# A change to a kernel

A Trainium2 kernel in raw Bass. Each change is traced through the code before it is run; then its result is given, and at the end why.

## The inputs

From the reference program:

~~~python
D_MODEL = 1024
BATCH = 1
SEQ = 256
DEPTH = 2
CHUNK = 64
Q_BLOCK = 128
MLA_HEADS = 8
MLA_NOPE = 64
MLA_ROPE = 32
MLA_V = 64
Q_LORA = 384
KV_LORA = 256
ROPE_THETA = 10000.0
SB_HEADS = 8
SB_DIM = 64
C_HEADS = 16
C_DIM = 64
LEFT_CHUNKS = 8
BAND = (LEFT_CHUNKS + 1) * CHUNK
REL_CLIP = 256
D_FF = -(-8 * D_MODEL // (3 * 256)) * 256
EVEN_IN = Q_LORA + KV_LORA + MLA_ROPE + 3 * SB_HEADS * SB_DIM
MIX_EVEN = MLA_HEADS * MLA_V + SB_HEADS * SB_DIM
MIX_ODD = C_HEADS * C_DIM
N_EVEN = (DEPTH + 1) // 2
N_ODD = DEPTH // 2
RMS_EPS = 1e-6
DEPTH_2 = 1
N_META = 16
D_CONV = D_MODEL
CONV_WIDTH = 31
N_HEADS = 8
HEAD_DIM = 128
N_KV_HEADS = 2
N_IDX_HEADS = 8
IDX_DIM = 64
TOPK_MAX = 256
D_FF_2 = 2816
FFN_CONV_WIDTH = 3
EPS = 1e-6
META_BONUS = 1e30
COLS = (
    2 * D_CONV,
    N_HEADS * HEAD_DIM,
    N_KV_HEADS * HEAD_DIM,
    N_KV_HEADS * HEAD_DIM,
    N_IDX_HEADS * IDX_DIM,
    IDX_DIM,
    N_IDX_HEADS,
    2 * D_MODEL,
)
D_IN_PROJ = sum(COLS)
def setup_inputs(seed=0):
    out = dict(first_inputs(seed))
    for name, value in second_inputs(seed + 1).items():
        if name != "x":
            out[name + "_2"] = value
    return out
def setup_inputs(seed=0):
    import zlib
    import numpy as np
    out = dict(_drawn_inputs(seed))
    spreads = {}
    factors = {'ev_g_cq': 5.797,
     'ev_g_ckv': 4.306,
     'od_rel_bias': 9.857,
     'conv_ln_g_2': 2.795,
     'conv_ln_b_2': 8.0,
     'conv_dw_b_2': 8.0,
     'ffn_dw_b_2': 8.0}
    for name, (base, spread) in spreads.items():
        noise = np.random.default_rng([zlib.crc32(name.encode()), seed]).standard_normal(out[name].shape)
        drawn = base * np.exp(spread * noise) if base else spread * noise
        out[name] = __import__('jax').numpy.asarray(drawn.astype(out[name].dtype))
    for name, factor in factors.items():
        out[name] = (out[name] * factor).astype(out[name].dtype)
    return out
~~~

## The kernel

This version passes the check below. Parts that the changes do not touch are left out, as marked.

~~~python
from contextlib import ExitStack
import numpy as np
import concourse.bass as bass
from concourse import mybir
F32 = mybir.dt.float32
F32R = mybir.dt.float32r
BF16 = mybir.dt.bfloat16
ACT = mybir.ActivationFunctionType
ALU = mybir.AluOpType
AX = mybir.AxisListType.X
P = 128
SEQ, D, META = 256, 1024, 16
T1, T2 = SEQ, SEQ + META
KT = D // P
DFF = 2816
FT = DFF // P
UC = 256
UNIT = KT * UC
RING, AHEAD, RAW = 4, 2, 4
EPS = 1e-6
MLA_H, NOPE, ROPE_D, VD = 8, 64, 32, 64
QL, KVL = 384, 256
SB_H, C_H, HD = 8, 16, 64
DH, KVH, IH, ID = 128, 2, 8, 64
TOPK = min(256, T2 // 4)
CONV_W, CHUNK = 31, 64
NEG, LOWEST, BONUS = -1e30, -3e38, 1e30
DOWN_KT = [(0, 6), (6, 6), (12, 5), (17, 5)]
# ... lines 29 to 35 left out
GAINS = {}
for _name, _rows in (("mix", 16), ("ffn", 16), ("final", 8), ("cq", 3), ("ckv", 2), ("mix2", 8),
                     ("ln_g", 8), ("ln_b", 8), ("dw_b", 8), ("ffn2", 8), ("final2", 8)):
    GAINS[_name] = (sum(r for _, r in GAINS.values()), _rows)
GAIN_ROWS = sum(r for _, r in GAINS.values())
def shape_constants():
# ... lines 42 to 48 left out
    def tables(dim, n):
        half = dim // 2
        inv = np.float32(10000.0) ** (-np.arange(0, dim, 2, dtype=np.float32) / np.float32(dim))
        ang = np.arange(n, dtype=np.float32)[:, None] * inv[None, :].astype(np.float32)
        rows = (np.arange(P) % dim) % half
# ... lines 54 to 64 left out
    where, at = {}, 0
    for name, a in parts.items():
        where[name] = (at, a.shape[1])
# ... lines 68 to 73 left out
class Phase:
    def __init__(self, plan, units, body, group=1, dmas=None, peel=0, pairs=4, widths=None, first=0):
        self.u0, self.units, self.body, self.group = plan["units"], units, body, group
        self.turns, self.rest = divmod(units, body)
        self.peel, self.pairs, self.first = peel, pairs, first
        self.groups = body // group
        self.used = list(plan["used"])
        self.dmas = dmas or [1] * units
        self.widths = widths or [UNIT] * units
        plan["units"] += units
        for n, d in enumerate(self.dmas):
            plan["loads"][(self.u0 + n) % RAW] += 16 * d
        for n in range(units // group):
            plan["used"][n % self.groups % pairs] += 1
        self.used_after = list(plan["used"])
        plan["phases"].append(self)
    def steps(self, eng):
        looped = self.turns - self.peel if self.turns - self.peel - self.first > 1 else 0
        for i in range(self.first if looped else 0):
            for k in range(self.body):
                yield i, k
        if looped:
            with eng.Fori(self.first, looped) as i:
                for k in range(self.body):
                    yield i, k
        for i in range(looped, self.turns):
            for k in range(self.body):
                yield i, k
        for k in range(self.rest):
            yield self.turns, k
    def unit(self, i, k):
        return i * self.body + (self.u0 + k)
    def pair(self, k):
        return k // self.group % self.groups % self.pairs
    def used_before(self, i, k):
        per_turn = max(1, self.groups // self.pairs)
        return i * per_turn + (self.used[self.pair(k)] + k // self.group % self.groups // self.pairs)
def build(nc, x, ev_w_in, ev_g_cq, ev_w_uq, ev_g_ckv, ev_w_ukv, ev_w_out, od_w_qkv, od_rel_bias,
# ... lines 112 to 114 left out
          final_norm_g_2, constants, where, out, debug=None):
    ctx = ExitStack()
    sems = {}
    def sem(name):
        if name not in sems:
            sems[name] = ctx.enter_context(nc.semaphore(name))
        return sems[name]
    def sb(name, shape, dt=F32, scope=None):
        return (scope or ctx).enter_context(nc.sbuf_tensor(name, shape, dt))
    raw = [sb(f"raw{s}", [P, UNIT]) for s in range(RAW)]
    w_hi = [sb(f"w_hi{s}", [P, UNIT], F32R) for s in range(RING)]
    w_lo = [sb(f"w_lo{s}", [P, UNIT], F32R) for s in range(RING)]
    h = sb("h", [P, KT, T2])
    u_hi = sb("u_hi", [P, KT, T2], F32R)
    u_lo = sb("u_lo", [P, KT, T2], F32R)
    work = sb("work", [P, KT, T2])
    const = sb("const", [P, constants.shape[1]])
    masks = sb("masks", [P, 4, P], BF16)
    gains = sb("gains", [P, GAIN_ROWS])
    ffn_dw = sb("ffn_dw", [P, 2, 2 * FT * 2])
    conv_w = sb("conv_w", [P, KT, CONV_W])
# ... lines 136 to 138 left out
    rstd_tok = sb("rstd_tok", [P, 2])
    def c(name):
        at, n = where[name]
        return const[:, at:at + n]
    ident, wide_ones = c("ident"), c("ones")
    ones = wide_ones[:, 0:P]
    ident_b, chunk_b, before_b, seen_b = (masks[:, n, :] for n in range(4))
    with ExitStack() as s:
        x_rows = sb("x_rows", [P, 2, D], scope=s)
        meta_rows = sb("meta_rows", [META, D], scope=s)
        x_stat = sb("x_stat", [P, 3, 2], scope=s)
        x_diag = sb("x_diag", [P, 2, P], scope=s)
        gain_rows = sb("gain_rows", [GAIN_ROWS, P], scope=s)
        dw_rows = sb("dw_rows", [2 * 2 * FT, 2, P], scope=s)
        conv_rows = sb("conv_rows", [CONV_W, D], scope=s)
    with ExitStack() as s:
        with ExitStack() as t:
            lat_hi = sb("lat_hi", [P, 5, T1], F32R, scope=t)
            lat_lo = sb("lat_lo", [P, 5, T1], F32R, scope=t)
        p1 = sb("p1", [P, 2, 512], scope=s)
        pt1 = sb("pt1", [P, 2, 1024], scope=s)
        stat1 = sb("stat1", [P, 4, 4, 3], scope=s)
        k_rope = sb("k_rope", [P, T1], scope=s)
# ... lines 162 to 220 left out
    o1 = o3 = work[:].rearrange("p a b -> p (a b)")[:, 0:2 * D].rearrange("p (b d) -> p b d", b=2)
# ... lines 222 to 226 left out
    above, equal = dots(0), dots(1)
    def biased_ap(e, b):
        return biased[:, e % 2, chk.cols[b]:chk.cols[b] + (b + 1) * P]
    ps = ctx.enter_context(nc.psum_tensor("ps", [P, 8, 512], F32))
    def paired(t):
        return t.rearrange("p (j t) n -> p j t n", t=2)
# ... lines 233 to 239 stand in the diff
    ph_down0 = Phase(plan, 16, 8, group=4, widths=DOWN_WIDTHS)
    ph_qk = Phase(plan, 8, 4, first=1)
    ph_v = Phase(plan, 4, 4)
    ph_out1 = Phase(plan, 4, 4, pairs=3)
    ph_ffn1 = Phase(plan, 2 * DFF // UC, 4, first=1)
    ph_down1 = Phase(plan, 16, 8, group=4, widths=DOWN_WIDTHS)
    ph_conv = Phase(plan, 8, 8, pairs=2)
    ph_idx = Phase(plan, 3, 3, dmas=[3, 1, 1], widths=[KT * (2 * ID + IH), UNIT, UNIT], pairs=2)
    ph_proj = Phase(plan, 6, 6, pairs=2)
    ph_gate = Phase(plan, 5, 5, pairs=2)
    ph_gate_b = Phase(plan, 3, 3, pairs=1)
# ... lines 251 to 256 left out
    landed, widths, count = [], [], [0] * RAW
    for ph in plan["phases"]:
# ... lines 259 to 262 left out
    raw_landed = [sem(f"raw_landed{n}") for n in range(RAW)]
    hi_done, lo_done, unit_done = sem("hi_done"), sem("lo_done"), sem("unit_done")
# ... lines 265 to 272 left out
        turns = range(ph.turns - ph.peel)
        return i, t, max(widths[t + j * ph.body] for j in turns)
    def split_hi(ph, i, k):
        if (u := split_unit(ph, i, k)) is None:
            return
# ... lines 278 to 298 stand in the diff
    def norm_act(name, src, nk, cols, dim, split=None):
        n = cols.stop - cols.start
        for kt in range(nk):
            square(src(kt), kt, n)
        norm_finish_act(name, nk, cols, dim, split)
    def norm_finish_act(name, nk, cols, dim, split=None):
        one, at, _ = norm_at[name]
        n = cols.stop - cols.start
        nc.scalar.wait_ge(sem("ss_done"), one + 1)
        nc.scalar.activation(log_ms[:, 0:n], ps[:, 7, 0:n], ACT.Ln, scale=1.0 / dim,
# ... lines 309 to 314 left out
    def norm_round_act(at, nk, n, hi):
        for kt in range(nk):
            nc.scalar.wait_ge(sem("un_done"), at + kt + 1)
            nc.scalar.activation(hi(kt), work[:, kt, 0:n], ACT.Copy).then_inc(sem("xh_done"), 1)
    def norm_pe(name, nk, n):
        at = norm_at[name][2]
        for kt in range(nk):
            nc.tensor.wait_ge(sem("sq_done"), at + kt + 1)
            mm = nc.tensor.matmul(ps[:, 7, 0:n], ones, work[:, kt, 0:n], start=kt == 0,
                                  stop=kt == nk - 1)
        mm.then_inc(sem("ss_done"), 1)
# ... lines 326 to 330 left out
    def fold_squares(name, n):
        for j in (1, 2, 3) if name in LATE else (1, 2):
            nc.gpsimd.wait_ge(sem("sq_done"), norm_at[name][2] + 2 * j + 2)
            wait(nc.gpsimd, sem("sq_folded"), folded[name] + j - 1)
            first = paired(work)[:, 0, :, 0:n]
            nc.gpsimd.tensor_tensor(first, first, paired(work)[:, j, :, 0:n], ALU.add).then_inc(sem("sq_folded"), 1)
    def square_sums(name, n):
# ... lines 338 to 344 left out
        mm.then_inc(sem("ss_done"), 1)
# ... lines 346 to 349 left out
        mm.then_inc(sem("ss_done"), 1)
    def late_roots(name):
        one = norm_at[name][0]
        nc.scalar.wait_ge(sem("ss_done"), one + 1)
# ... lines 354 to 357 left out
    split_at = {}
    for name, nk in (("mix0", KT), ("cq", 3), ("ckv", 2), ("o0", KT), ("ffn0", KT), ("mix1", KT),
                     ("o1", KT), ("ffn1", KT), ("mix2", KT), ("o2", KT), ("ln", KT),
                     ("merge", KT), ("ffn2", KT)):
        split_at[name] = xl_total[0]
        xl_total[0] += nk
    def norm_dve(name, src, gain, nk, n, split=None, into=None, roots=None):
        one = norm_at[name][0]
        g0 = GAINS[gain[0]][0] + gain[1]
        def lo(kt):
            nc.vector.wait_ge(sem("xh_done"), split_at[name] + kt + 1)
            nc.vector.tensor_tensor(split[1](kt), work[:, kt, 0:n], split[0](kt).bitcast(F32),
                                    ALU.subtract).then_inc(sem("xl_done"), 1)
        nc.vector.wait_ge(sem("rstd_done"), one + 1)
        for kt in range(nk):
            dst = work[:, kt, 0:n] if into is None else into(kt)
            nc.vector.scalar_tensor_tensor(out=dst, in0=src(kt), scalar=gains[:, g0 + kt:g0 + kt + 1],
                                           in1=rstd[:, 0:n] if roots is None else roots, op0=ALU.mult,
                                           op1=ALU.mult)\
                .then_inc(sem("un_done"), 1)
            if split is not None and kt >= 1:
                lo(kt - 1)
        if split is not None:
            lo(nk - 1)
    def u_h(n):
        return lambda kt: u_hi[:, kt, 0:n]
    def u_l(n):
        return lambda kt: u_lo[:, kt, 0:n]
    C1, C2, CF = slice(META, T2), slice(0, T2), slice(META - 2, T2)
    NF = CF.stop - CF.start
    def h_at(cols):
        return lambda kt: h[:, kt, cols]
    def product(out_ap, pairs, start=True, stop=True):
        for n, (a_h, a_l, b_h, b_l) in enumerate(pairs):
            nc.tensor.matmul(out_ap, a_h, b_h, start=start and n == 0, stop=False)
            nc.tensor.matmul(out_ap, a_h, b_l, start=False, stop=False)
            mm = nc.tensor.matmul(out_ap, a_l, b_h, start=False, stop=stop and n == len(pairs) - 1)
        return mm
    def feature_tile(out_ap, s, nk, n, col, xh, xl, x0=0, start=True, stop=True):
        hi, lo = pw(w_hi[s], nk, n), pw(w_lo[s], nk, n)
        return product(out_ap, [(hi[:, kt, col:col + P], lo[:, kt, col:col + P], xh(x0 + kt), xl(x0 + kt))
                                for kt in range(nk)], start, stop)
    def token_tile(out_ap, s, nk, n, cols, xh, xl, x0=0):
        hi, lo = pw(w_hi[s], nk, n), pw(w_lo[s], nk, n)
        return product(out_ap, [(xh(x0 + kt), xl(x0 + kt), hi[:, kt, cols], lo[:, kt, cols])
                                for kt in range(nk)])
    def begin_unit(ph, i, k):
        s = (ph.u0 + k) % RING
        nc.tensor.wait_ge(lo_done, ph.unit(i, k) + 1)
# ... lines 407 to 409 left out
    def by_tokens(ph, i, k):
# ... lines 411 to 414 left out
        mm.then_inc(unit_done, 1)
    def two_tiles(ph, i, k, n, xh, xl, ready=None):
        s, p = begin_unit(ph, i, k)
        outs = [ps[:, 2 * p + t, 0:n] for t in range(2)]
        if ready is None:
            for t in range(2):
                mm = feature_tile(outs[t], s, KT, UC, t * P, xh, xl)
        else:
            hi, lo = pw(w_hi[s], KT, UC), pw(w_lo[s], KT, UC)
            for kt in range(KT):
                nc.tensor.wait_ge(sem("xl_done"), split_at[ready] + kt + 1)
                for t in range(2):
                    cols = slice(t * P, (t + 1) * P)
                    mm = product(outs[t], [(hi[:, kt, cols], lo[:, kt, cols], xh(kt), xl(kt))],
                                 kt == 0, kt == KT - 1)
        mm.then_inc(unit_done, 1)
    def down_unit(name, ph, i, k):
        s, p = begin_unit(ph, i, k)
        k0, nk = DOWN_KT[k % 4]
        if k < 4:
            nc.tensor.wait_ge(sem("ffn_lo"), 2 + FFN[name] + (k0 + nk + 1) // 2)
        for t in range(2):
# ... lines 437 to 442 stand in the diff
    class Attention:
        def __init__(self, name, heads, blocks, dv, banks, bufs, o, lag=1, pe_lag=None, out_lag=None, act_out=False):
            self.soft = {"mla": 0, "chunk": MLA_H, "dsa": MLA_H + C_H}.get(name)
            self.base, self.turns, self.blocks, self.dv, self.lag = ATT[name], heads // 4, blocks, dv, lag
            self.heads = heads
# ... lines 448 to 452 left out
            self.cols, at = [], 0
# ... lines 454 to 482 left out
        def S(self, e, b):
            _, nq, keys = self.blocks[b]
            return ps[0:nq, self.s_banks[e % len(self.s_banks)],
                      self.cols[b]:self.cols[b] + sum(n for _, n in keys)]
        def P(self, e, b, key=None):
            _, nq, keys = self.blocks[b]
            at = self.cols[b] + (0 if key is None else sum(n for _, n in keys[:key]))
            n = sum(n for _, n in keys) if key is None else keys[key][1]
            return self.p[0:nq, e % 2, at:at + n]
        def pt_ps(self, e, b, key):
            _, nq, keys = self.blocks[b]
            bank, at = self.tcols[b][key]
            return ps[0:keys[key][1], self.pt_banks[e % len(self.pt_banks)][bank], at:at + nq]
        def PT(self, e, b, key):
            _, nq, keys = self.blocks[b]
            bank, at = self.tcols[b][key]
# ... lines 499 to 556 left out
        def act(self, scale, src, between=None):
# ... lines 558 to 599 left out
        def dve(self, scale, src, before=None, between=None):
# ... lines 601 to 625 left out
    def pad_heads(att, q, q_dst, extra=None):
        for i, e in att.steps(nc.gpsimd):
# ... lines 628 to 630 left out
            rows = slice(64 * (e % 2), 64 * (e % 2) + 64)
# ... lines 632 to 641 left out
        _, nq, keys = att.blocks[b]
# ... lines 643 to 686 left out
    Q_ROPES = [(0, 4), (4, 8), (8, 10)]
# ... lines 688 to 694 left out
        for js, bank in turn_groups(n):
# ... lines 696 to 700 left out
    def turn_act(first, n, hi, skip=0):
        for js, bank in turn_groups(n):
            nc.scalar.wait_ge(sem("turned"), first + js[-1] + 1)
            nc.scalar.activation(tiles_ap(hi, js, n - skip), bank.rearrange("p (t n) -> p t n", n=n)[:, :, skip:],
                                 ACT.Copy).then_inc(sem("xh_done"), len(js))
    def turn_dve(name, n, hi, lo, skip=0):
        for js, bank in turn_groups(n):
            nc.vector.wait_ge(sem("xh_done"), split_at[name] + js[-1] + 1)
            nc.vector.tensor_tensor(tiles_ap(lo, js, n - skip), bank.rearrange("p (t n) -> p t n", n=n)[:, :, skip:],
                                    tiles_ap(hi, js, n - skip).bitcast(F32), ALU.subtract)\
                .then_inc(sem("xl_done"), len(js))
    def operands_ready(name, nk=KT):
        nc.tensor.wait_ge(sem("xl_done"), split_at[name] + nk)
    def residual_dve(ph, cols, group=1, late=None, roots=None):
# ... lines 715 to 738 left out
            .then_inc(sem("xh_done"), 1)
# ... lines 740 to 742 left out
        nc.vector.wait_ge(sem("xh_done"), j * 2 + (split_at[name] + t + 1))
        nc.vector.scalar_tensor_tensor(out=paired(u_lo)[:, j, t, 0:T1], in0=paired(h)[:, j, t, C1], scalar=gain,
                                       in1=paired(u_hi)[:, j, t, 0:T1].bitcast(F32), op0=ALU.mult, op1=ALU.subtract)\
            .then_inc(sem("xl_done"), 1)
# ... lines 747 to 751 left out
    def residual_act(ph, cols, group=1, late=None):
        n = cols.stop - cols.start
        before = 4 * [ph_out0, ph_down0, ph_out1, ph_down1, ph_merge, ph_down2].index(ph)
# ... lines 755 to 833 left out
    def column_units(w, per):
        def unit(i, k):
            if isinstance(i, int):
                return w[:, (i * per + k) * UC:(i * per + k + 1) * UC].rearrange("(k p) n -> p k n", p=P)
            whole = w.shape[1] // (per * UC)
            return w[:, 0:whole * per * UC].rearrange("(k p) (i m n) -> p k i m n", p=P, m=per, n=UC)[:, :, i, k, :]
        return unit
# ... lines 841 to 843 left out
    def begin_load(ph, i, k):
        wait(nc.sync, lo_done, ph.unit(i, k) - (RAW - 1))
        nc.sync.sem_inc(sem("slot_taken"), 1)
        s = (ph.u0 + k) % RAW
        return raw[s], raw_landed[s]
    def load(ph, i, k, src, nk=KT, n=UC):
        slot, landed_sem = begin_load(ph, i, k)
        nc.sync.dma_start(pw(slot, nk, n), src).then_inc(landed_sem, 16)
    def load_columns(ph, w):
        src = column_units(w, ph.body)
        for i, k in ph.steps(nc.sync):
            load(ph, i, k, src(i, k))
    def load_turns(ph, first, second):
        a, b = column_units(first, ph.body // 2), column_units(second, ph.body // 2)
        for i, k in ph.steps(nc.sync):
            load(ph, i, k, (a if k % 2 == 0 else b)(i, k // 2))
    def load_down(ph, w):
        src = down_units(w)
        for i, k in ph.steps(nc.sync):
            load(ph, i, k, src(i, k // 4, k % 4), nk=DOWN_KT[k % 4][1])
    block = ctx.enter_context(nc.Block())
    @block.sync
# ... lines 866 to 872 stand in the diff
                at, n = GAINS[name]
                nc.sync.dma_start(gain_rows[at:at + n, :], src.rearrange("a (r p) -> (a r) p", p=P)).then_inc(rows, 16)
            taps = ffn_dw_w_2[0]
            nc.sync.dma_start(dw_rows[:, 0, :], taps[0:2].rearrange("w (t p) -> (w t) p", p=P)).then_inc(rows, 16)
# ... lines 877 to 904 stand in the diff
            u = ev_w_uq[0].rearrange("(k p) (g a n) -> p k g a n", p=P, g=2, a=4)
            for kt in range(3):
                nc.sync.dma_start(v[:, kt, 0:256].rearrange("p (a n) -> p a n", a=4),
                                  u[:, kt, k, :, 0:NOPE]).then_inc(landed_sem, 16)
                nc.sync.dma_start(v[:, kt, 256:384].rearrange("p (a n) -> p a n", a=4),
                                  u[:, kt, k, :, NOPE:]).then_inc(landed_sem, 16)
        for k in range(2):
            slot, landed_sem = begin_load(ph_lat, 0, 2 + k)
            v = pw(slot, 2, 512)
            u = ev_w_ukv[0].rearrange("(k p) (a n) -> p k a n", p=P, a=MLA_H)
            for kt in range(2):
                nc.sync.dma_start(v[:, kt, :].rearrange("p (a n) -> p a n", a=MLA_H),
                                  u[:, kt, :, k * NOPE:(k + 1) * NOPE]).then_inc(landed_sem, 16)
# ... lines 918 to 927 left out
        slot, landed_sem = begin_load(ph_idx, 0, 0)
        v, u, at = pw(slot, KT, 2 * ID + IH), w.rearrange("(k p) n -> p k n", p=P), 2 * D + 8 * UC
        for r in range(2):
            nc.sync.dma_start(v[:, :, r * ID:(r + 1) * ID], u[:, :, at:at + ID]).then_inc(landed_sem, 16)
        nc.sync.dma_start(v[:, :, 2 * ID:], u[:, :, at + ID:at + ID + IH]).then_inc(landed_sem, 16)
# ... lines 933 to 943 left out
        for half in range(2):
            for t in range(2):
                cols = slice(half * 512, (half + 1) * 512)
                sp.wait_ge(sem(f"out_copied{t}"), half + 1)
                nc.sync.dma_start(out[0, t * P:(t + 1) * P, cols], out_rows[:, t, cols]).then_inc(sem("out_stored"), 16)
        sp.wait_ge(sem("out_stored"), 64)
    @block.gpsimd
    def _(pool):
        pool.wait_ge(sem("gains_ready"), 1)
# ... lines 953 to 958 left out
        def rope_part(i, e):
            if isinstance(i, int) and i == e == 0:
                pool.wait_ge(sem("rope_done"), 3)
            rows = slice(32 * e, 32 * e + 32)
# ... lines 963 to 982 left out
        for n in range(IH):
            e = n % 2
            rows = slice(64 * e, 64 * e + 64)
            wait(pool, sem("idx_pad"), n)
            wait(pool, sem("idx_scored"), n - 1)
            nc.gpsimd.tensor_copy(q_cur[rows, e, :], qi[rows, n // 2, :]).then_inc(sem("idx_pad"), 1)
# ... lines 989 to 993 left out
            wait(pool, sem("at_scores"), n + (dsa.base - 1))
            wait(pool, sem("pad_done"), n + dsa.base)
            nc.gpsimd.tensor_copy(q_cur[:, e % 2, :], q_d[:, n, :]).then_inc(sem("pad_done"), 1)
        fold_squares("ffn2", NF)
        fold_squares("final2", T1)
# ... lines 999 to 1006 stand in the diff
        act.wait_ge(sem("x_squared"), 1)
        act.wait_ge(sem("eps_ready"), 1)
# ... lines 1009 to 1016 stand in the diff
            p = ph_in.pair(k)
            act.wait_ge(unit_done, k + 1)
            src = pair_ap(p, T1)
            if k < 2:
                a = nc.scalar.activation(lat[:, 2 * k:2 * k + 2, :], src, ACT.Copy)
            elif k == 2:
                nc.scalar.activation(lat[:, 4, :], ps[:, 2 * p, 0:T1], ACT.Copy)
                a = nc.scalar.activation(k_rope[:], ps[:, 2 * p + 1, 0:T1], ACT.Copy)
# ... lines 1025 to 1033 left out
            cols = slice(0, T1)
# ... lines 1035 to 1040 left out
            elif k == 3:
                norm_finish_act("cq", 3, cols, QL, (lambda kt: lat_hi[:, kt, :],))
                act.wait_ge(sem("xl_done"), split_at["cq"] + 3)
# ... lines 1044 to 1047 left out
        for i, k in ph_lat.steps(act):
            split_hi(ph_lat, i, k)
            p = ph_lat.pair(k)
            act.wait_ge(unit_done, ph_lat.unit(i, k) + 1)
# ... lines 1052 to 1061 left out
        def softplus_log(n, e):
            b0 = n + (stk.base + 1)
            bank = ps[:, stk.s_banks[e], 0:stk.width]
# ... lines 1065 to 1087 left out
        residual_act(ph_out0, C1, late="ffn0")
        ffn_act("ffn0", ph_ffn0)
        act.preload_act_table_set("natural_log_exp_and_others")
        residual_act(ph_down0, C1, group=4, late="mix1")
# ... lines 1092 to 1105 left out
        residual_act(ph_out1, C1, late="ffn1")
        ffn_act("ffn1", ph_ffn1)
        act.preload_act_table_set("natural_log_exp_and_others")
        residual_act(ph_down1, C1, group=4)
        norm_finish_act("final", KT, C1, D)
        for kt in range(KT):
# ... lines 1112 to 1118 left out
            act.wait_ge(sem("xl_done"), split_at["mix2"] + KT)
# ... lines 1120 to 1191 left out
        nc.scalar.activation(log_ms[:, 0:NF], ps[:, 6, 0:NF], ACT.Ln, scale=1.0 / D, bias=eps[:]).then_inc(sem("ln_log"), 1)
        act.wait_ge(sem("ln_log"), 1)
        nc.scalar.activation(rstd[:, 0:NF], log_ms[:, 0:NF], ACT.Exp, scale=-0.5).then_inc(sem("ln_rstd"), 1)
        for kt in range(KT):
            act.wait_ge(sem("ln_scaled"), kt + 1)
            g, b = GAINS["ln_g"][0] + kt, GAINS["ln_b"][0] + kt
            nc.scalar.activation(work[:, kt, 0:NF], work[:, kt, 0:NF], ACT.Silu, scale=gains[:, g:g + 1],
                                 bias=gains[:, b:b + 1]).then_inc(sem("ln_silu"), 1)
        act.wait_ge(unit_done, ph_wo.unit(0, 3) + 1)
        for kt in range(KT):
            act.wait_ge(sem("ln_silu"), kt + 1)
            nc.scalar.activation(u_hi[:, kt, 0:NF], work[:, kt, 0:NF], ACT.Copy).then_inc(sem("xh_done"), 1)
        splits_act(ph_pw)
        act.wait_ge(unit_done, ph_pw.unit(0, 3) + 1)
        for j in range(4):
            act.wait_ge(sem("pw_added"), j + 1)
            nc.scalar.activation(paired(u_hi)[:, j, :, 0:NF], paired(work)[:, j, :, 0:NF], ACT.Copy).then_inc(sem("xh_done"), 2)
# ... lines 1209 to 1211 left out
        def f2_hi(j, s):
            act.wait_ge(sem("f2_mul"), j + 3)
            nc.scalar.activation(paired(a_hi)[:, j], act_a[:, s], ACT.Copy).then_inc(sem("ffn_hi"), 1)
        for i, k in ph_ffn2.steps(act):
# ... lines 1216 to 1219 left out
            act.wait_ge(unit_done, ph_ffn2.unit(i, k) + 1)
            act.wait_ge(sem("f2_mul"), j + 1)
            for t in range(2):
                tile = j * 2 + (t + (k % 2) * FT)
                dst = (cva if k % 2 == 0 else cvb)[:, s, t, :]
                a = nc.scalar.activation(dst, ps[:, 2 * p + t, 0:T1], ACT.Identity,
                                         scale=ffn_dw[:, 0, bass.ds(tile, 1)], bias=ffn_dw[:, 1, bass.ds(tile + 2 * FT, 1)])
            a.then_inc(sem("f2_tap0"), 1)
            if k % 2:
                first = ph_ffn2.pair(k - 1)
                act.wait_ge(pair_read[first], ph_ffn2.used_before(i, k - 1) + 1)
# ... lines 1231 to 1234 left out
        residual_act(ph_down2, C1, group=4)
        norm_finish_act("final2", KT, C1, D)
        for half in range(2):
            act.wait_ge(sem("out_turned"), half + 1)
            nc.scalar.activation(out_rows[:, 0, half * 512:(half + 1) * 512], ps[:, half, :], ACT.Copy)\
# ... lines 1240 to 1273 stand in the diff
                pe.wait_ge(sem("ln_done"), norm_at["cq"][0] + 1)
                norm_pe("ckv", 2, T1)
        operands_ready("ckv", 2)
        lh, ll = (lambda kt: lat_hi[:, kt, :]), (lambda kt: lat_lo[:, kt, :])
        for i, k in ph_lat.steps(pe):
            s, p = begin_unit(ph_lat, i, k)
# ... lines 1280 to 1283 left out
            elif k == 2:
# ... lines 1285 to 1292 left out
            mm.then_inc(unit_done, 1)
            if k in (1, 2):
                wait(pe, pair_read[ph_lat.pair(k - 1)], ph_lat.used_before(0, k - 1) + 1)
            if k == 1:
                pe.wait_ge(sem("tables_landed"), 16)
                pairs_read(pe, ph_in)
                rope_pe(c("rot32"), rope_tiles[0:2], T1, 0, [4, 5])
            elif k == 2:
                rope_pe(c("rot32"), rope_tiles[2:], T1, 2, [4, 5])
        pairs_read(pe, ph_lat)
        pe.wait_ge(sem("consts_ready"), 1)
# ... lines 1304 to 1311 left out
        for i, k in ph_qk.steps(pe):
            if i == 0 and k == 3:
                pe.wait_ge(sem("tok_copied"), 1)
            two_tiles(ph_qk, i, k, T1, uh, ul, "mix1" if i == k == 0 else None)
            if i == k == 0:
                late_sums("mix1")
            if i == 0 and k == 1:
                pe.wait_ge(sem("rstd_done"), norm_at["mix1"][0] + 1)
# ... lines 1320 to 1334 left out
        uh, ul = u_h(T2), u_l(T2)
# ... lines 1336 to 1371 left out
        for i, k in ph_gate.steps(pe):
            two_tiles(ph_gate, i, k, NF, uh_f, ul_f)
            if k < len(Q_ROPES):
                pairs_read(pe, ph_proj)
                pe.wait_ge(sem("idx_relu"), IH)
                lo, hi = Q_ROPES[k]
# ... lines 1378 to 1400 left out
        def channel_sums(j):
            pe.wait_ge(sem("conv_tap"), 2 * (CONV_W - 1) * (j + 1))
# ... lines 1403 to 1424 left out
        for j in range(KT):
            pe.wait_ge(sem("un_done"), norm_at["final2"][1] + j + 1)
            for t in range(2):
                mm = nc.tensor.transpose(ps[:, 2 * t + j // 4, (j % 4) * P:(j % 4 + 1) * P],
                                         work[:, j, t * P:(t + 1) * P], ident)
# ... lines 1430 to 1432 left out
    def _(dve):
        links = [0]
        def link(ins):
            links[0] += 1
            ins.then_inc(sem("vector_link"), 1)
# ... lines 1438 to 1468 stand in the diff
            elif k == 4:
                norm_dve("ckv", lambda kt: lat[:, 3 + kt, :], ("ckv", 0), 2, T1,
                         (lambda kt: lat_hi[:, 3 + kt, :], lambda kt: lat_lo[:, 3 + kt, :]))
        for i, k in ph_lat.steps(dve):
            split_lo(ph_lat, i, k)
            if k == 1:
                dve.wait_ge(sem("tables_landed"), 16)
                rope_dve(rope_tiles[0:2], c("cos32"), c("sin32"), T1, 0, rope_t, [4, 5])
            elif k == 2:
                rope_dve(rope_tiles[2:], c("cos32"), c("sin32"), T1, 2, rope_t, [4, 5])
        mla.dve((NOPE + ROPE_D) ** -0.5, mla.S)
        def softplus_sums(n, e):
# ... lines 1481 to 1488 left out
            for b, (_, _, keys) in enumerate(BLOCKS1):
                lo, hi = stk.cols[b], stk.cols[b] + sum(m for _, m in keys)
# ... lines 1491 to 1496 left out
            nc.vector.tensor_tensor(st[:, 4, :], z, st[:, 3, :], ALU.subtract).then_inc(sem("st_t"), 1)
# ... lines 1498 to 1509 left out
        residual_dve(ph_out0, C1, late="ffn0")
        ffn_dve("ffn0", ph_ffn0)
        residual_dve(ph_down0, C1, group=4, late="mix1", roots=rstd[:, 0:T1])
        for i, k in ph_qk.steps(dve):
            split_lo(ph_qk, i, k)
            p = ph_qk.pair(k)
            dve.wait_ge(unit_done, ph_qk.unit(i, k) + 1)
# ... lines 1517 to 1535 left out
        residual_dve(ph_out1, C1, late="ffn1")
        ffn_dve("ffn1", ph_ffn1)
        residual_dve(ph_down1, C1, group=4, roots=rstd[:, 0:T1])
# ... lines 1539 to 1542 left out
        def conv(steps):
            for _ in range(steps):
# ... lines 1545 to 1551 left out
                for tile in (2 * j, 2 * j + 1):
                    src, tap = cin[:, tile, w + CF.start:w + CF.stop], conv_w[:, tile, w:w + 1]
# ... lines 1554 to 1577 left out
        def top_round(r):
            src = acc if r == 0 else left
# ... lines 1580 to 1606 left out
                    nc.vector.tensor_tensor(acc[:, lo:hi], acc[:, lo:hi], c("seen_mask"), ALU.add)
# ... lines 1608 to 1612 left out
        for i, k in ph_gate.steps(dve):
# ... lines 1614 to 1616 left out
            if k < len(Q_ROPES):
                lo, hi = Q_ROPES[k]
                rope_dve(q_tiles[lo:hi], c("cos128"), c("sin128"), T2, 8 + lo, rope4, [4, 5, 6, 7])
        last = (TOPK - 1) % 8
        for b, lo, hi in spans:
# ... lines 1622 to 1625 left out
        for b, lo, hi in spans:
# ... lines 1627 to 1630 left out
        for b, lo, hi in spans:
# ... lines 1632 to 1636 left out
        for lo, hi in ((META, 144), (288, 416)):
            a = nc.vector.tensor_tensor(left[:, lo:hi], left[:, lo:hi], c("seen_mask"), ALU.add)
# ... lines 1639 to 1667 left out
            dve.wait_ge(sem("xh_done"), split_at["ln"] + kt + 1)
            nc.vector.tensor_tensor(u_lo[:, kt, 0:NF], work[:, kt, 0:NF], u_hi[:, kt, 0:NF].bitcast(F32), ALU.subtract)\
                .then_inc(sem("xl_done"), 1)
        for kt in range(KT):
            ln_lo(kt)
        dve.wait_ge(sem("xl_done"), split_at["ln"] + KT)
# ... lines 1674 to 1684 left out
            dve.wait_ge(sem("xh_done"), split_at["merge"] + 2 * j + 2)
            nc.vector.tensor_tensor(paired(u_lo)[:, j, :, 0:NF], paired(work)[:, j, :, 0:NF], paired(u_hi)[:, j, :, 0:NF].bitcast(F32), ALU.subtract)\
                .then_inc(sem("xl_done"), 2)
# ... lines 1688 to 1713 left out
        residual_dve(ph_down2, C1, group=4)
        norm_dve("final2", h_at(C1), ("final2", 0), KT, T1)
        for half in range(2):
# ... lines 1717 to 1724 left out
def kernel(**inputs):
# ... lines 1726 to 1729 left out
    for name in _INS:
        a = np.ascontiguousarray(inputs[name])
        arrays[f"in_{name}"] = a
        args[name] = nc.dram_tensor(f"in_{name}", a.shape, mybir.dt.from_np(a.dtype), kind="ExternalInput").ap()
    constants, where = shape_constants()
    arrays["in_constants"] = constants
    args["constants"] = nc.dram_tensor("in_constants", constants.shape, F32, kind="ExternalInput").ap()
    args["out"] = nc.dram_tensor("out_0", (1, SEQ, D), F32, kind="ExternalOutput").ap()
    build(nc, where=where, **args)
    r = run_bass_kernel_spmd(nc, [arrays], core_ids=[0])
    return r.results[0]["out_0"]
~~~

## The check

Each version is built for the chip and then run in the instruction-level simulator with its race detector on. The run must end, and the outputs must be finite and agree with the reference within bounds. A version can fail by a data race, a semaphore race, a deadlock, NaN or inf, wrong values, a read of memory that it has not written, or a refusal by the build. The simulator fills memory that was never written with NaN and refuses most reads of bytes that still belong to an earlier tile.

## Change 1, to the kernel above

~~~diff
--- before.py
+++ after.py
@@ -233,7 +233,7 @@
     def pw(s, nk, n):
         return s[:, 0:nk * n].rearrange("p (k n) -> p k n", k=nk)
     plan = {"units": 0, "loads": [0] * RAW, "used": [0, 0, 0, 0], "phases": []}
-    ph_in = Phase(plan, 9, 9, dmas=[1, 1, 5, 1, 1, 1, 1, 1, 1], pairs=3)
+    ph_in = Phase(plan, 9, 9, dmas=[1, 1, 2, 1, 1, 1, 1, 1, 1], pairs=3)
     ph_lat = Phase(plan, 4, 4, dmas=[6, 6, 2, 2], widths=[3 * 384] * 2 + [2 * 512] * 2, pairs=2)
     ph_out0 = Phase(plan, 4, 4, pairs=3)
     ph_ffn0 = Phase(plan, 2 * DFF // UC, 4, first=1)
@@ -278,21 +278,37 @@
         turn, t, n = u
         nc.scalar.wait_ge(raw_landed[t % RAW], turn * (16 * ph.body // RAW) + landed[t])
         wait(nc.scalar, unit_done, turn * ph.body + (t - (RING - 1)))
+        if ph is ph_in and t == LATENT:
+            for to, of in latent_parts(w_hi[t], raw[t]):
+                a = nc.scalar.activation(to, of, ACT.Copy)
+            a.then_inc(hi_done, 1)
+            return
         nc.scalar.activation(w_hi[t % RING][:, 0:n], raw[t % RAW][:, 0:n], ACT.Copy).then_inc(hi_done, 1)
     def split_lo(ph, i, k):
         if (u := split_unit(ph, i, k)) is None:
             return
         turn, t, n = u
         nc.vector.wait_ge(hi_done, turn * ph.body + (t + 1))
+        if ph is ph_in and t == LATENT:
+            for (to, of), (hi, _) in zip(latent_parts(w_lo[t], raw[t]), latent_parts(w_hi[t], raw[t])):
+                a = nc.vector.tensor_tensor(to, of, hi.bitcast(F32), ALU.subtract)
+            a.then_inc(lo_done, 1)
+            return
         nc.vector.tensor_tensor(w_lo[t % RING][:, 0:n], raw[t % RAW][:, 0:n], w_hi[t % RING][:, 0:n].bitcast(F32),
                                 ALU.subtract).then_inc(lo_done, 1)
+    LATENT, HALF = 2, UNIT // 2
+    def latent_parts(to, of):
+        to, of = pw(to, KT, UC), pw(of, KT, UC)
+        return [(to[:, :, 0:P], of[:, :, 0:P]),
+                (to[:, :, P:UC].rearrange("p k (r n) -> p k r n", r=4),
+                 of[:, :, P:P + ROPE_D].unsqueeze(2).to_broadcast([P, KT, 4, ROPE_D]))]
     prologue = Phase({"units": -AHEAD, "loads": [0] * RAW, "used": [0] * 4, "phases": []}, AHEAD, AHEAD)
     norm_at, norm_n = {}, [0, 0, 0]
     for name, nk, nsq in (("mix0", KT, 0), ("cq", 3, 3), ("ckv", 2, 2), ("ffn0", KT, KT), ("mix1", KT, KT),
                           ("ffn1", KT, KT), ("final", KT, KT), ("mix2", KT, KT), ("ffn2", KT, KT), ("final2", KT, KT)):
         norm_at[name] = tuple(norm_n)
         norm_n[0] += 1
-        norm_n[1] += 0 if name in ("ffn0", "mix1", "ffn1") else nk
+        norm_n[1] += 0 if name in ("mix0", "ffn0", "mix1", "ffn1") else nk
         norm_n[2] += nsq
     def square(src, kt, n):
         nc.scalar.activation(work[:, kt, 0:n], src, ACT.Square).then_inc(sem("sq_done"), 1)
@@ -437,6 +453,8 @@
             mm = feature_tile(ps[:, 2 * p + t, 0:T1], s, nk, UC, t * P, lambda kt: a_hi[:, kt, :],
                               lambda kt: a_lo[:, kt, :], x0=k0, start=k % 4 == 0, stop=k % 4 == 3)
         mm.then_inc(unit_done, 1)
+    def half_bank(p):
+        return ps[:, p, :].rearrange("p (t n) -> p t n", t=2)
     def pair_ap(p, n):
         return ps[:, 2 * p:2 * p + 2, 0:n]
     ATT = {"mla": 0, "stick": MLA_H, "chunk": MLA_H + SB_H, "dsa": MLA_H + SB_H + C_H}
@@ -866,7 +884,7 @@
     def _(sp):
         def load_rows():
             rows = sem("rows_landed")
-            for name, src in (("mix", g_mix), ("ffn", g_ffn), ("final", g_final.unsqueeze(0)), ("cq", ev_g_cq),
+            for name, src in (("ffn", g_ffn), ("final", g_final.unsqueeze(0)), ("cq", ev_g_cq),
                               ("ckv", ev_g_ckv), ("mix2", mix_norm_g_2), ("ln_g", conv_ln_g_2),
                               ("ln_b", conv_ln_b_2), ("dw_b", conv_dw_b_2), ("ffn2", ffn_norm_g_2),
                               ("final2", final_norm_g_2.unsqueeze(0))):
@@ -877,28 +895,30 @@
             nc.sync.dma_start(dw_rows[0:2 * FT, 1, :], taps[2].rearrange("(t p) -> t p", p=P)).then_inc(rows, 16)
             nc.sync.dma_start(dw_rows[2 * FT:, 1, :], ffn_dw_b_2[0].rearrange("(t p) -> t p", p=P)).then_inc(rows, 16)
             nc.sync.dma_start(conv_rows[:], conv_dw_w_2[0]).then_inc(rows, 16)
-        early = where["rot32"][0]
-        nc.sync.dma_start(x_rows[:], x[0].rearrange("(b p) d -> p b d", p=P)).then_inc(sem("x_landed"), 16)
-        nc.sync.dma_start(const[:, 0:early], constants[:, 0:early]).then_inc(sem("x_landed"), 16)
-        nc.sync.dma_start(meta_rows[:], meta_tokens_2).then_inc(sem("x_landed"), 16)
+        early, idents = where["rot32"][0], P
+        nc.sync.dma_start(const[:, 0:idents], constants[:, 0:idents]).then_inc(sem("ident_landed"), 16)
+        nc.sync.dma_start(gain_rows[0:16, :], g_mix.rearrange("a (r p) -> (a r) p", p=P)).then_inc(sem("mix_landed"), 16)
+        for b in range(2):
+            nc.sync.dma_start(x_rows[:, b, :], x[0, b * P:(b + 1) * P, :]).then_inc(sem(f"x_landed{b}"), 16)
         w = ev_w_in[0]
         rope_col, b_col = QL + KVL, QL + KVL + ROPE_D
-        for k in range(9):
-            if k < 2:
-                load(ph_in, 0, k, column_units(w[:, 0:2 * UC], 9)(0, k))
-                if k == 0:
-                    load_rows()
-            elif k == 2:
-                slot, landed_sem = begin_load(ph_in, 0, k)
-                v, u = pw(slot, KT, UC), w.rearrange("(k p) n -> p k n", p=P)
-                nc.sync.dma_start(v[:, :, 0:P], u[:, :, 2 * UC:rope_col]).then_inc(landed_sem, 16)
-                for r in range(4):
-                    at = P + r * ROPE_D
-                    nc.sync.dma_start(v[:, :, at:at + ROPE_D], u[:, :, rope_col:b_col]).then_inc(landed_sem, 16)
-            else:
-                load(ph_in, 0, k, column_units(w[:, b_col:], 9)(0, k - 3))
-                if k == 4:
-                    nc.sync.dma_start(const[:, early:], constants[:, early:]).then_inc(sem("tables_landed"), 16)
+        slot, landed_sem = begin_load(ph_in, 0, 0)
+        first = column_units(w[:, 0:2 * UC], 9)(0, 0)
+        nc.sync.dma_start(pw(slot, KT, UC)[:, 0:KT // 2, :], first[:, 0:KT // 2, :]).then_inc(sem("half_landed"), 16)
+        nc.sync.dma_start(pw(slot, KT, UC)[:, KT // 2:, :], first[:, KT // 2:, :]).then_inc(landed_sem, 16)
+        load(ph_in, 0, 1, column_units(w[:, 0:2 * UC], 9)(0, 1))
+        slot, landed_sem = begin_load(ph_in, 0, LATENT)
+        v, u = pw(slot, KT, UC), w.rearrange("(k p) n -> p k n", p=P)
+        nc.sync.dma_start(v[:, :, 0:P], u[:, :, 2 * UC:rope_col]).then_inc(landed_sem, 16)
+        nc.sync.dma_start(v[:, :, P:P + ROPE_D], u[:, :, rope_col:b_col]).then_inc(landed_sem, 16)
+        for k in range(3, 9):
+            load(ph_in, 0, k, column_units(w[:, b_col:], 9)(0, k - 3))
+            if k == 3:
+                nc.sync.dma_start(meta_rows[:], meta_tokens_2).then_inc(sem("rows_landed"), 16)
+                load_rows()
+                nc.sync.dma_start(const[:, idents:early], constants[:, idents:early]).then_inc(sem("const_landed"), 16)
+            elif k == 4:
+                nc.sync.dma_start(const[:, early:], constants[:, early:]).then_inc(sem("tables_landed"), 16)
         for k in range(2):
             slot, landed_sem = begin_load(ph_lat, 0, k)
             v = pw(slot, 3, 384)
@@ -999,8 +1019,8 @@
     @block.scalar
     def _(act):
         act.preload_act_table_set("natural_log_exp_and_others")
-        act.wait_ge(sem("x_landed"), 48)
         for b in range(2):
+            act.wait_ge(sem(f"x_landed{b}"), 16)
             a = nc.scalar.activation(work[:].rearrange("p a b -> p (a b)")[:, b * D:(b + 1) * D], x_rows[:, b, :],
                                      ACT.Square, accum_out=x_stat[:, 0, b:b + 1])
         a.then_inc(sem("x_squared"), 1)
@@ -1009,8 +1029,19 @@
         nc.scalar.activation(x_stat[:, 1, :], x_stat[:, 0, :], ACT.Ln, scale=1.0 / D, bias=eps[:]).then_inc(sem("ln_done"), 1)
         act.wait_ge(sem("ln_done"), 1)
         nc.scalar.activation(x_stat[:, 2, :], x_stat[:, 1, :], ACT.Exp, scale=-0.5).then_inc(sem("rstd_done"), 1)
-        split_hi(prologue, 0, 0)
-        norm_round_act(0, KT, T1, u_h(T1))
+        def x_hi(kt):
+            act.wait_ge(sem("x_scaled"), kt + 1)
+            act.wait_ge(sem("mix_ready"), 1)
+            g = GAINS["mix"][0] + kt
+            nc.scalar.activation(u_hi[:, kt, 0:T1], ps[:, kt, 0:T1], ACT.Copy, scale=gains[:, g:g + 1]).then_inc(sem("xh_done"), 1)
+        act.wait_ge(sem("half_landed"), 16)
+        nc.scalar.activation(w_hi[0][:, 0:HALF], raw[0][:, 0:HALF], ACT.Copy).then_inc(sem("half_hi"), 1)
+        for kt in range(2):
+            x_hi(kt)
+        act.wait_ge(raw_landed[0], landed[0])
+        nc.scalar.activation(w_hi[0][:, HALF:], raw[0][:, HALF:], ACT.Copy).then_inc(hi_done, 1)
+        for kt in range(2, KT):
+            x_hi(kt)
         split_hi(prologue, 0, 1)
         for i, k in ph_in.steps(act):
             split_hi(ph_in, i, k)
@@ -1240,34 +1271,63 @@
                 .then_inc(sem("out_copied0"), 1)
     @block.tensor
     def _(pe):
-        pe.wait_ge(sem("x_landed"), 48)
-        for j in range(KT):
-            cols = slice(j * P, (j + 1) * P)
-            nc.tensor.transpose(ps[:, j, 0:META], meta_rows[:, cols], ident[0:META, 0:META])
+        pe.wait_ge(sem("ident_landed"), 16)
+        pe.wait_ge(sem("mix_landed"), 16)
+        nc.tensor.transpose(ps[:, 7, 0:16], gain_rows[0:16, :], ident[0:16, 0:16]).then_inc(sem("mix_turned"), 1)
+        pe.wait_ge(sem("diag_ready"), 1)
+        pe.wait_ge(sem("mix_ready"), 1)
+        for kt in range(KT):
             for b in range(2):
-                mm = nc.tensor.transpose(ps[:, j, META + b * P:META + (b + 1) * P], x_rows[:, b, cols], ident)
-            mm.then_inc(sem("x_turned"), 1)
-        pe.wait_ge(sem("rows_landed"), 16 * 15)
-        pe.wait_ge(sem("h_copied"), KT)
-        nc.tensor.transpose(ps[:, 0, 0:GAIN_ROWS], gain_rows[:], ident[0:GAIN_ROWS, 0:GAIN_ROWS])
-        for n in range(2):
+                mm = nc.tensor.matmul(ps[:, kt, b * P:(b + 1) * P], x_rows[:, b, kt * P:(kt + 1) * P], x_diag[:, b, :],
+                                      start=True, stop=True)
+            mm.then_inc(sem("x_scaled"), 1)
+        def h_turns(half):
+            if half:
+                pe.wait_ge(sem("h_copied"), 2)
+            for bank in (6, 7):
+                for t in range(2):
+                    j = 4 * half + 2 * (bank - 6) + t
+                    for b in range(2):
+                        mm = nc.tensor.transpose(ps[:, bank, t * T1 + b * P:t * T1 + (b + 1) * P],
+                                                 x_rows[:, b, j * P:(j + 1) * P], ident)
+                mm.then_inc(sem("h_turned"), 1)
+        def row_turns():
+            pe.wait_ge(sem("rows_landed"), 16 * 15)
+            pe.wait_ge(sem("h_copied"), 4)
+            nc.tensor.transpose(ps[:, 6, 0:GAIN_ROWS], gain_rows[:], ident[0:GAIN_ROWS, 0:GAIN_ROWS])
             rows = 4 * FT
-            nc.tensor.transpose(ps[:, 1 + n, 0:rows], dw_rows[:, n, :], ident[0:rows, 0:rows])
-        for j in range(KT):
-            mm = nc.tensor.transpose(ps[:, 3, j * CONV_W:(j + 1) * CONV_W], conv_rows[:, j * P:(j + 1) * P],
-                                     ident[0:CONV_W, 0:CONV_W])
-        mm.then_inc(sem("rows_turned"), 1)
-        pe.wait_ge(sem("diag_ready"), 1)
-        for b in range(2):
-            mm = nc.tensor.matmul(ps[:, 7, b * P:(b + 1) * P], ones, x_diag[:, b, :], start=True, stop=True)
-        mm.then_inc(sem("ss_done"), 1)
-        pe.wait_ge(sem("gains_ready"), 1)
+            for n in range(2):
+                nc.tensor.transpose(ps[:, 6, P + n * rows:P + (n + 1) * rows], dw_rows[:, n, :], ident[0:rows, 0:rows])
+            for j in range(KT):
+                nc.tensor.transpose(ps[:, 6, 3 * P + j * META:3 * P + (j + 1) * META], meta_rows[:, j * P:(j + 1) * P],
+                                    ident[0:META, 0:META])
+            for j in range(KT):
+                mm = nc.tensor.transpose(ps[:, 7, j * CONV_W:(j + 1) * CONV_W], conv_rows[:, j * P:(j + 1) * P],
+                                         ident[0:CONV_W, 0:CONV_W])
+            mm.then_inc(sem("rows_turned"), 1)
+            pe.sem_inc(sem("ss_done"), 1)
         uh, ul = u_h(T1), u_l(T1)
         for i, k in ph_in.steps(pe):
-            if k < 7:
-                two_tiles(ph_in, i, k, T1, uh, ul, "mix0" if k == 0 else None)
+            if k == 0:
+                pe.wait_ge(sem("half_lo"), 1)
+                pe.wait_ge(sem("xl_done"), 2)
+                hi, lo = pw(w_hi[0], KT, UC), pw(w_lo[0], KT, UC)
+                for kt in range(KT):
+                    if kt == KT // 2:
+                        pe.wait_ge(lo_done, 1)
+                    pe.wait_ge(sem("xl_done"), split_at["mix0"] + kt + 1)
+                    for t in range(2):
+                        cols = slice(t * P, (t + 1) * P)
+                        mm = product(ps[:, t, 0:T1], [(hi[:, kt, cols], lo[:, kt, cols], uh(kt), ul(kt))], kt == 0, kt == KT - 1)
+                mm.then_inc(unit_done, 1)
+            elif k < 7:
+                two_tiles(ph_in, i, k, T1, uh, ul)
             else:
                 by_tokens(ph_in, i, k)
+            if k < 2:
+                h_turns(k)
+            elif k == 2:
+                row_turns()
             if k == 3:
                 norm_pe("cq", 3, T1)
             elif k == 4:
@@ -1438,31 +1498,55 @@
             dve.wait_ge(sem("vector_link"), links[0])
         dve.sem_inc(sem("ffn_lo"), 2)
         dve.sem_inc(sem("f2_mul"), 2)
-        dve.wait_ge(sem("x_landed"), 48)
         nc.vector.memset(eps[:], EPS).then_inc(sem("eps_ready"), 1)
-        for j in range(KT):
-            dve.wait_ge(sem("x_turned"), j + 1)
-            nc.vector.tensor_copy(h[:, j, :], ps[:, j, 0:T2]).then_inc(sem("h_copied"), 1)
+        dve.wait_ge(sem("mix_turned"), 1)
+        nc.vector.tensor_copy(gains[:, 0:16], ps[:, 7, 0:16]).then_inc(sem("mix_ready"), 1)
         dve.wait_ge(sem("rstd_done"), 1)
+        dve.wait_ge(sem("ident_landed"), 16)
         for b in range(2):
             a = nc.vector.tensor_scalar(x_diag[:, b, :], ident, x_stat[:, 2, b:b + 1], None, ALU.mult)
         a.then_inc(sem("diag_ready"), 1)
-        split_lo(prologue, 0, 0)
-        dve.wait_ge(sem("rows_turned"), 1)
-        nc.vector.tensor_copy(gains[:], ps[:, 0, 0:GAIN_ROWS])
-        nc.vector.tensor_copy(ffn_dw[:], ps[:, 1:3, 0:4 * FT])
-        nc.vector.tensor_copy(conv_w[:], ps[:, 3, 0:KT * CONV_W].rearrange("p (k w) -> p k w", w=CONV_W))\
-            .then_inc(sem("gains_ready"), 1)
-        dve.wait_ge(sem("gains_ready"), 1)
-        dve.wait_ge(sem("h_copied"), KT)
-        dve.wait_ge(sem("ss_done"), 1)
-        norm_dve("mix0", h_at(C1), ("mix", 0), KT, T1, (u_h(T1), u_l(T1)), roots=ps[:, 7, 0:T1])
-        for n, name in enumerate(("ident", "chunk_mask", "before_mask", "seen_mask")):
-            a = nc.vector.tensor_copy(masks[:, n, :], c(name))
-        a.then_inc(sem("consts_ready"), 1)
+        def x_lo(kt):
+            dve.wait_ge(sem("xh_done"), split_at["mix0"] + kt + 1)
+            dve.wait_ge(sem("mix_ready"), 1)
+            g = GAINS["mix"][0] + kt
+            nc.vector.scalar_tensor_tensor(out=u_lo[:, kt, 0:T1], in0=ps[:, kt, 0:T1], scalar=gains[:, g:g + 1],
+                                           in1=u_hi[:, kt, 0:T1].bitcast(F32), op0=ALU.mult, op1=ALU.subtract)\
+                .then_inc(sem("xl_done"), 1)
+        dve.wait_ge(sem("half_hi"), 1)
+        nc.vector.tensor_tensor(w_lo[0][:, 0:HALF], raw[0][:, 0:HALF], w_hi[0][:, 0:HALF].bitcast(F32), ALU.subtract)\
+            .then_inc(sem("half_lo"), 1)
+        for kt in range(2):
+            x_lo(kt)
+        dve.wait_ge(hi_done, 1)
+        nc.vector.tensor_tensor(w_lo[0][:, HALF:], raw[0][:, HALF:], w_hi[0][:, HALF:].bitcast(F32), ALU.subtract)\
+            .then_inc(lo_done, 1)
+        for kt in range(2, KT):
+            x_lo(kt)
         split_lo(prologue, 0, 1)
+        def h_copies(half):
+            for n in range(2):
+                dve.wait_ge(sem("h_turned"), 2 * half + n + 1)
+                j = 4 * half + 2 * n
+                nc.vector.tensor_copy(h[:, j:j + 2, C1], half_bank(6 + n)).then_inc(sem("h_copied"), 1)
+        def row_copies():
+            dve.wait_ge(sem("rows_turned"), 1)
+            nc.vector.tensor_copy(h[:, :, 0:META], ps[:, 6, 3 * P:4 * P].rearrange("p (k n) -> p k n", k=KT))
+            nc.vector.tensor_copy(gains[:, 16:], ps[:, 6, 16:GAIN_ROWS])
+            nc.vector.tensor_copy(ffn_dw[:], ps[:, 6, P:P + 8 * FT].rearrange("p (a b) -> p a b", a=2))
+            nc.vector.tensor_copy(conv_w[:], ps[:, 7, 0:KT * CONV_W].rearrange("p (k w) -> p k w", w=CONV_W))\
+                .then_inc(sem("gains_ready"), 1)
+            dve.wait_ge(sem("gains_ready"), 1)
+            dve.wait_ge(sem("const_landed"), 16)
+            for n, name in enumerate(("ident", "chunk_mask", "before_mask", "seen_mask")):
+                a = nc.vector.tensor_copy(masks[:, n, :], c(name))
+            a.then_inc(sem("consts_ready"), 1)
         for i, k in ph_in.steps(dve):
             split_lo(ph_in, i, k)
+            if k < 2:
+                h_copies(k)
+            elif k == 2:
+                row_copies()
             if k == 3:
                 norm_dve("cq", lambda kt: lat[:, kt, :], ("cq", 0), 3, T1,
                          (lambda kt: lat_hi[:, kt, :], lambda kt: lat_lo[:, kt, :]))
~~~

### Trace

1. The hunks, in order.
- `ph_in` dmas for unit 2 go from 5 to 2.
- `split_hi` and `split_lo` gain a LATENT branch on `w_hi[2]`, `w_lo[2]` and `raw[2]`; `latent_parts` broadcasts 32 columns four times; "mix0" no longer counts in `un_done`.
- `half_bank` is a new view of one PSUM bank.
- Sync: `x_landed` becomes `ident_landed`, `x_landed0/1` and `const_landed`, and the `g_mix` load gets `mix_landed`; unit 0 is loaded in halves; the row loads move after unit 3.
- ACT: `x_hi` reads banks 0 to 7 and writes `u_hi`; `w_hi[0]` is made in halves.
- PE: scaled transposes go into banks 0 to 7; `h_turns` uses banks 6 and 7 after units 0 and 1; `row_turns` uses banks 6 and 7 after unit 2; the wait on `gains_ready` is gone.
- DVE: `x_lo`, `h_copies` and `row_copies` replace the old prologue.

2. Load counts. `load_rows` had 11 gain loads, 3 into `dw_rows` and 1 of `conv_rows`, 15 in all. It now has 10 + 3 + 1 = 14, and `meta_rows` adds one to `rows_landed`. `16 * 15` is met exactly. Unit 2 issues two DMAs, matching `dmas` 2. Unit 0 puts 16 on `raw_landed[0]` and 16 on its own `half_landed`, and ACT waits on each before reading that half. Closed.

3. The latent unit. Columns 160 to 255 of each k-row of `raw[2]` are not loaded. Are they read? `of[:, :, P:P + ROPE_D].unsqueeze(2).to_broadcast(...)` reads only columns 128 to 159. The operands have three free dimensions, 8 x 4 x 32. The Trainium skill gives the two-tensor layout as three 3-D patterns, which fits if the partition dimension is counted apart, as its [step, count] description suggests. `a.then_inc(hi_done, 1)` keeps one increment per unit. No fault found.

4. Scaled transposes. Bank 7 first holds the mix gains; `pe.wait_ge(sem("mix_ready"), 1)` comes before the first `x_scaled` matmul, so DVE has read them. ACT reads bank kt after `x_scaled` kt+1, and DVE reads bank kt after `xh_done` kt+1, so the two never share a bank. Unit 0 writes banks 0 and 1 after `xl_done` 2, which follows both readers of both banks. Unit 1 writes banks 2 and 3 after `xl_done` 8. Closed.

5. Unit 0's weights. PE waits `half_lo` 1 for kt 0 to 3 and `lo_done` 1 from kt 4. DVE increments `half_lo` on the first half and `lo_done` on the second. The slices 0:1024 and 1024:2048 match `pw` rows 0 to 3 and 4 to 7. Closed.

6. `h_turns`. Half 0 writes banks 6 and 7 after unit 0, hence after `xl_done` 8. Half 1 waits `h_copied` 2. DVE waits `h_turned` 1, 2, 3, 4. `row_turns` waits `h_copied` 4 before reusing the banks. Bank 6 columns: gains from 0, taps 128 to 303, meta 384 to 511. Bank 7 holds 8 x 31 = 248 columns of `conv_w`. Sizes close.

7. After `row_turns`, who next writes bank 7? At k == 3 PE runs `norm_pe("cq", 3, T1)`, whose matmuls write `ps[:, 7, 0:256]`. DVE reads `ps[:, 7, 0:KT * CONV_W]` in `row_copies` and signals with `gains_ready`. Does PE wait for that read? The removed block had `pe.wait_ge(sem("gains_ready"), 1)`; the new PE block has none.

8. Indirect orders for step 7. Unit 3 needs `lo_done` 4. DVE handles unit k+2 in trip k, as the prologue with `AHEAD` = 2 shows: unit 3 in trip 1, unit 4 at the start of trip 2, and only then `row_copies`; unit 5 is in trip 3. So `lo_done` 4 is reached before `row_copies`. `norm_pe` itself waits only on `sq_done`, raised by ACT squares. ACT's trip 2 follows `unit_done` 3, which PE raises before `row_turns`. Some of ACT's lines around the squares and three lines of `begin_unit` are left out; the printed lines give no chain from DVE's bank 7 read to PE's bank 7 write. This is an unordered read against a write, and the PSUM page warns that hardware does not arbitrate such a bank.

9. The same `norm_pe` reads `ones`, a slice of `const`. Only columns 0 to 127 come with `ident_landed`, and those hold `ident`, so `ones` lies later. Its DMA raises `const_landed`, or `tables_landed` if it lies past `early`. The printed wait on `const_landed` is DVE's in `row_copies`, after the copies of step 8. PE formerly held `x_landed` 48. PE's `tables_landed` wait comes only in `ph_lat`. So no printed wait of PE on `const_landed` or `tables_landed` comes before this read of `ones`.

10. Scoped storage. `x_rows` and its companions are closed before `lat_hi`, `p1` and the rest are opened, so the space is shared. Bytes per partition, from the scope's base:
- `x_rows` 0 to 8192, `meta_rows` to 12288, `x_stat` (24 bytes) to 12312, `x_diag` to 13336, `gain_rows` to 13848.
- Second scope, after `lat_*` is closed: `p1` 0 to 4096, `pt1` to 12288, `stat1` (192 bytes) to 12480, `k_rope` to 13504.

If the allocator stacks them in this order, `k_rope` covers the first 168 bytes of `gain_rows`; small padding leaves an overlap. ACT writes `k_rope` at k == 2 after `unit_done` 3. PE reads `gain_rows` in `row_turns`, issued after unit 2 has raised `unit_done` to 3. Nothing printed makes ACT wait for `rows_turned` or `gains_ready`. Formerly all row transposes came before unit 0. This is a second likely race.

11. Remaining places. `pe.sem_inc(sem("ss_done"), 1)` replaces the mix0 increment, so the "cq" wait for 2 is still met by `norm_pe`. It needs no completion meaning, since the mix0 reader is gone. `norm_at` drops mix0's eight `un_done`, matching the removed `norm_dve`. DVE's wait for `rows_turned` in trip 2 needs PE past unit 2 and `h_copied` 4, which DVE gave in trip 1. No cycle is seen.

12. Weighing. Counts, bank widths and waits in the prologue hold. The fault is in moving row work into the unit loop: bank 7's reader and the storage under `k_rope` lose the order that came from doing everything before unit 0. The earliest of these is the `k_rope` overlap at unit 2, dependent on the layout; bank 7 at k == 3 rests on the printed waits. Both are the same kind of failure, with left-out ACT lines as the remaining doubt. The forecast is a data race.

Verdict before the run: it fails with a data race (chance of passing: 9 in 100).

### Result

The version failed with a data race.

~~~text
RaceCondition: Single-core race (core 0)
WRITE(k_rope) without proper synchronization with prior op READ(gain_rows) which is PE instruction #178, but this WRITE is only synchronized with PE instructions through #177.
Prior Instruction I-3026 :  PE Matmult wait:S[h_copied]>=4 out=[dt.float32@ps_set+3072:[[4096, 128], [1, 93]]] in=[dt.float32@const_set:[[2768, 93], [1, 93]], dt.float32@gain_rows_set:[[128, 93], [1, 128]]] start_tensor_calc=True stop_tensor_calc=True is_transpose=True tile_size=(128, 128) tile_position=(0, 0) 
Current Instruction I-993 : ACT Activation out=[dt.float32@k_rope_set:[[256, 128], [1, 256]]] in=[dt.float32@ps_set+2560:[[4096, 128], [1, 256]], 0, 1, 0] func=ActivationFunctionType.Copy  update:S[pair_read2]++1
~~~

## Trying a fix

Step 10 found it: PE instruction #178 is the `gain_rows` transpose in `row_turns`, while ACT's `k_rope` write is ordered only through #177, unit 2's end. ACT needs `rows_turned`. Step 7 names the same slip at `norm_pe("cq", 3, T1)`: PE needs `gains_ready`; a wait on `const_landed` is added there too.

~~~diff
--- before.py
+++ after.py
@@ -1052,4 +1052,5 @@
                 a = nc.scalar.activation(lat[:, 2 * k:2 * k + 2, :], src, ACT.Copy)
             elif k == 2:
+                act.wait_ge(sem("rows_turned"), 1)
                 nc.scalar.activation(lat[:, 4, :], ps[:, 2 * p, 0:T1], ACT.Copy)
                 a = nc.scalar.activation(k_rope[:], ps[:, 2 * p + 1, 0:T1], ACT.Copy)
@@ -1330,4 +1331,6 @@
                 row_turns()
             if k == 3:
+                pe.wait_ge(sem("gains_ready"), 1)
+                pe.wait_ge(sem("const_landed"), 16)
                 norm_pe("cq", 3, T1)
             elif k == 4:
~~~

`rows_turned` follows all staged-row reads, so `k_rope` and later ACT writes are ordered; the PE waits cover bank 7 and `ones`, which lies before `early` because the old prologue used it after `x_landed` 48. ACT splits unit 4 before its new wait, so DVE can reach `row_copies`, and PE raises `rows_turned` before unit 3: no cycle shows. No count changes. Left-out lines could still hide another overlap, but a pass is likely. Chance of passing: 84 in 100.

The patched version passed the check.

The run confirms that the patched version passes in the simulator; it was not run on a chip. The patch cures the fault and keeps the change. The copy of `lat[:, 4, :]` now also waits for the row transposes, although only the `k_rope` write needs that on the printed lines, so ACT's overlap with `row_turns` is given up there. The run of the patched version does not show that the `gains_ready` or `const_landed` wait is necessary.

## Why change 1 failed

The rule comes from the message and the code: a reuse of bytes must follow the earlier reader. Previously the row transposes preceded unit 0, and the Trainium skill's TensorE page says that matmuls complete in program order, so ACT's wait on `unit_done` covered them.

On a chip (not run) ACT and PE run independently, so gain rows can be overwritten before they are turned; that is harm.

The trace in hindsight. Step 10 decided it. The message gives no byte count, so the 168 bytes rest on the stacking: the result confirms that the two buffers overlap, not their exact addresses. The counts hold on recount: 14 + 1 row loads, 93 gain rows, bank 6 taps 128 to 303, 248 `conv_w` columns. Steps 7 and 8 named bank 7, and step 9 named `ones`; the patched version orders both, although no message shows a race on either. Whether left-out lines already ordered them is unsettled; step 8 also rested partly on left-out ACT lines, as it said.

To carry over. When work on scoped buffers moves later than an instruction whose semaphore used to cover it, add up the byte ranges of the scopes that reuse the space and check that each new writer is ordered after the moved reader, by a wait of its own or through a chain of waits; do the same for its PSUM bank when a wait such as `gains_ready` is removed.
